# Rescheduling of the up-projection head and tail pairs: order of the seven products, tags of the output-sum tiles, placement of the sums, and program order on the sync DMAs

A Trainium2 kernel in Tile, reviewed for correctness before it was run.

## The reference

~~~python
import math
import jax, jax.numpy as jnp
from jax import lax
import numpy as np
D_MODEL = 1024
BATCH = 1
SEQ = 1024
DEPTH = 1
SSD_HEADS = 16
SSD_HEAD_DIM = 64
SSD_WIDTH = SSD_HEADS * SSD_HEAD_DIM
SSD_GROUPS = 2
SSD_STATE = 128
CONV_WIDTH = 4
CHUNK = 128
CONV_CH = SSD_WIDTH + 2 * SSD_GROUPS * SSD_STATE
ATT_HEADS = 16
ATT_HEAD_DIM = 64
ATT_WIDTH = ATT_HEADS * ATT_HEAD_DIM
Q_BLOCK = 128
MIX_WIDTH = SSD_WIDTH + ATT_WIDTH
IN_SIZES = (SSD_WIDTH, CONV_CH, SSD_HEADS, ATT_WIDTH, ATT_WIDTH, ATT_WIDTH, ATT_HEADS)
IN_WIDTH = sum(IN_SIZES)
D_FF = 4 * D_MODEL
EPS = 1e-5
kernel_name = "hymba_ssd_fox_sqrelu_block"
def rmsnorm(x, w):
    xf = x.astype(jnp.float32)
    y = xf * lax.rsqrt(jnp.mean(xf * xf, axis=-1, keepdims=True) + EPS)
    return (y * w.astype(jnp.float32)).astype(x.dtype)
def causal_dwconv(u, w, b):
    out = lax.conv_general_dilated(
        u, w[:, None, :].astype(u.dtype), window_strides=(1,),
        padding=[(CONV_WIDTH - 1, 0)], dimension_numbers=("NWC", "WIO", "NWC"),
        feature_group_count=u.shape[-1])
    return out + b
def segsum(a):
    cum = jnp.cumsum(a, axis=-1)
    diff = cum[..., :, None] - cum[..., None, :]
    l = a.shape[-1]
    mask = jnp.tril(jnp.ones((l, l), dtype=bool))
    return jnp.where(mask, diff, -jnp.inf)
def ssd_chunked(xh, a, bmat, cmat):
    bsz, T = xh.shape[:2]
    nc = T // CHUNK
    r = SSD_HEADS // SSD_GROUPS
    f32 = jnp.float32
    x = xh.astype(f32).reshape(bsz, nc, CHUNK, SSD_GROUPS, r, SSD_HEAD_DIM)
    a = a.astype(f32).reshape(bsz, nc, CHUNK, SSD_GROUPS, r).transpose(0, 3, 4, 1, 2)
    B = bmat.astype(f32).reshape(bsz, nc, CHUNK, SSD_GROUPS, SSD_STATE)
    C = cmat.astype(f32).reshape(bsz, nc, CHUNK, SSD_GROUPS, SSD_STATE)
    a_cum = jnp.cumsum(a, axis=-1)
    ldec = jnp.exp(segsum(a))
    cb = jnp.einsum("bclgn,bcsgn->bcgls", C, B)
    y_diag = jnp.einsum("bcgls,bgrcls,bcsgrp->bclgrp", cb, ldec, x)
    decay_states = jnp.exp(a_cum[..., -1:] - a_cum)
    states = jnp.einsum("bclgn,bgrcl,bclgrp->bcgrpn", B, decay_states, x)
    chunk_decay = jnp.exp(a_cum[..., -1])
    def step(h, inp):
        s_c, d_c = inp
        return h * d_c[..., None, None] + s_c, h
    h0 = jnp.zeros((bsz, SSD_GROUPS, r, SSD_HEAD_DIM, SSD_STATE), f32)
    _, prev = lax.scan(step, h0, (jnp.moveaxis(states, 1, 0), jnp.moveaxis(chunk_decay, -1, 0)))
    y_off = jnp.einsum("bclgn,cbgrpn,bgrcl->bclgrp", C, prev, jnp.exp(a_cum))
    return (y_diag + y_off).reshape(bsz, T, SSD_HEADS, SSD_HEAD_DIM)
def forgetting_attention(q, k, v, log_f):
    T = q.shape[2]
    scale = 1.0 / math.sqrt(ATT_HEAD_DIM)
    c = jnp.cumsum(log_f, axis=-1)
    outs = []
    for i in range(T // Q_BLOCK):
        qs, qe = i * Q_BLOCK, (i + 1) * Q_BLOCK
        s = jnp.einsum("bhqd,bhkd->bhqk", q[:, :, qs:qe], k[:, :, :qe]).astype(jnp.float32) * scale
        s = s + (c[:, :, qs:qe, None] - c[:, :, None, :qe])
        mask = (qs + jnp.arange(Q_BLOCK))[:, None] >= jnp.arange(qe)[None, :]
        p = jax.nn.softmax(jnp.where(mask, s, -jnp.inf), axis=-1)
        outs.append(jnp.einsum("bhqk,bhkd->bhqd", p.astype(v.dtype), v[:, :, :qe]))
    return jnp.concatenate(outs, axis=2)
def hybrid_mixer(h, w_in, conv_w, conv_b, dt_bias, a_log, d_skip, ssd_norm_w, f_bias, w_out):
    bsz, T, _ = h.shape
    proj = jnp.einsum("btd,de->bte", h, w_in)
    idx = np.cumsum(IN_SIZES)[:-1].tolist()
    z, xbc, dt_raw, q, k, v, f_raw = jnp.split(proj, idx, axis=-1)
    xbc = jax.nn.silu(causal_dwconv(xbc, conv_w, conv_b))
    xs, bm, cm = jnp.split(xbc, [SSD_WIDTH, SSD_WIDTH + SSD_GROUPS * SSD_STATE], axis=-1)
    xs = xs.reshape(bsz, T, SSD_HEADS, SSD_HEAD_DIM)
    bm = bm.reshape(bsz, T, SSD_GROUPS, SSD_STATE)
    cm = cm.reshape(bsz, T, SSD_GROUPS, SSD_STATE)
    dt = jax.nn.softplus(dt_raw.astype(jnp.float32) + dt_bias.astype(jnp.float32))
    A = -jnp.exp(a_log.astype(jnp.float32))
    y = ssd_chunked(xs.astype(jnp.float32) * dt[..., None], A * dt, bm, cm)
    y = y + d_skip.astype(jnp.float32)[:, None] * xs.astype(jnp.float32)
    y = y.reshape(bsz, T, SSD_WIDTH) * jax.nn.silu(z.astype(jnp.float32))
    yg = y.reshape(bsz, T, SSD_GROUPS, SSD_WIDTH // SSD_GROUPS)
    yg = yg * lax.rsqrt(jnp.mean(yg * yg, axis=-1, keepdims=True) + EPS)
    y_ssd = (yg.reshape(bsz, T, SSD_WIDTH) * ssd_norm_w.astype(jnp.float32)).astype(h.dtype)
    heads = lambda t: t.reshape(bsz, T, ATT_HEADS, ATT_HEAD_DIM).transpose(0, 2, 1, 3)
    log_f = jax.nn.log_sigmoid(f_raw.astype(jnp.float32) + f_bias.astype(jnp.float32)).transpose(0, 2, 1)
    o = forgetting_attention(heads(q), heads(k), heads(v), log_f)
    y_att = o.transpose(0, 2, 1, 3).reshape(bsz, T, ATT_WIDTH).astype(h.dtype)
    return jnp.einsum("bte,ed->btd", jnp.concatenate([y_ssd, y_att], axis=-1), w_out)
def setup_inputs(seed: int = 0) -> dict:
    key = jax.random.key(seed)
    ks = jax.random.split(key, 16)
    f32 = jnp.float32
    L = DEPTH
    x = jax.random.normal(ks[0], (BATCH, SEQ, D_MODEL), f32)
    norm_mix_w = 1.0 + 0.01 * jax.random.normal(ks[1], (L, D_MODEL), f32)
    w_in = jax.random.normal(ks[2], (L, D_MODEL, IN_WIDTH), f32) * D_MODEL ** -0.5
    conv_w = jax.random.uniform(ks[3], (L, CONV_WIDTH, CONV_CH), f32, -1.0, 1.0) * CONV_WIDTH ** -0.5
    conv_b = 0.01 * jax.random.normal(ks[4], (L, CONV_CH), f32)
    dt0 = jnp.exp(jax.random.uniform(ks[5], (L, SSD_HEADS), f32, math.log(1e-3), math.log(1e-1)))
    dt_bias = dt0 + jnp.log(-jnp.expm1(-dt0))
    a_log = jnp.log(jax.random.uniform(ks[6], (L, SSD_HEADS), f32, 1.0, 16.0))
    d_skip = 1.0 + 0.01 * jax.random.normal(ks[7], (L, SSD_HEADS), f32)
    ssd_norm_w = 1.0 + 0.01 * jax.random.normal(ks[8], (L, SSD_WIDTH), f32)
    f_bias = jax.random.uniform(ks[9], (L, ATT_HEADS), f32, 1.0, 4.0)
    w_out = jax.random.normal(ks[10], (L, MIX_WIDTH, D_MODEL), f32) * MIX_WIDTH ** -0.5
    norm_mlp_w = 1.0 + 0.01 * jax.random.normal(ks[11], (L, D_MODEL), f32)
    w_up = jax.random.normal(ks[12], (L, D_MODEL, D_FF), f32) * D_MODEL ** -0.5
    w_down = jax.random.normal(ks[13], (L, D_FF, D_MODEL), f32) * D_FF ** -0.5
    norm_final_w = 1.0 + 0.01 * jax.random.normal(ks[14], (D_MODEL,), f32)
    return {"x": x, "norm_mix_w": norm_mix_w, "w_in": w_in, "conv_w": conv_w, "conv_b": conv_b,
            "dt_bias": dt_bias, "a_log": a_log, "d_skip": d_skip, "ssd_norm_w": ssd_norm_w,
            "f_bias": f_bias, "w_out": w_out, "norm_mlp_w": norm_mlp_w, "w_up": w_up,
            "w_down": w_down, "norm_final_w": norm_final_w}
def reference(x, norm_mix_w, w_in, conv_w, conv_b, dt_bias, a_log, d_skip, ssd_norm_w,
              f_bias, w_out, norm_mlp_w, w_up, w_down, norm_final_w):
    h = x
    for l in range(DEPTH):
        h = h + hybrid_mixer(rmsnorm(h, norm_mix_w[l]), w_in[l], conv_w[l], conv_b[l], dt_bias[l],
                             a_log[l], d_skip[l], ssd_norm_w[l], f_bias[l], w_out[l])
        u = jnp.square(jax.nn.relu(jnp.einsum("btd,df->btf", rmsnorm(h, norm_mlp_w[l]), w_up[l])))
        h = h + jnp.einsum("btf,fd->btd", u, w_down[l])
    return rmsnorm(h, norm_final_w)
_first_inputs = setup_inputs
def setup_inputs(seed=0):
    import zlib
    import numpy as np
    out = dict(_first_inputs(seed))
    spreads = {}
    factors = {'norm_mix_w': 5.512,
     'conv_b': 16.973,
     'd_skip': 64.0,
     'ssd_norm_w': 51.944,
     'norm_mlp_w': 34.227,
     'norm_final_w': 32.946}
    for name, (base, spread) in spreads.items():
        noise = np.random.default_rng([zlib.crc32(name.encode()), seed]).standard_normal(out[name].shape)
        drawn = base * np.exp(spread * noise) if base else spread * noise
        out[name] = __import__('jax').numpy.asarray(drawn.astype(out[name].dtype))
    for name, factor in factors.items():
        out[name] = (out[name] * factor).astype(out[name].dtype)
    return out
_narrow_inputs = setup_inputs
def setup_inputs(seed=0):
    out = dict(_narrow_inputs(seed))
    wider = {'d_skip': 12.0, 'ssd_norm_w': 6.1, 'norm_mlp_w': 5.48, 'norm_final_w': 6.46}
    for name, times in wider.items():
        mean = out[name].mean()
        out[name] = (mean + times * (out[name] - mean)).astype(out[name].dtype)
    return out
_drawn_inputs = setup_inputs
def setup_inputs(seed=0):
    import zlib
    import numpy as np
    out = dict(_drawn_inputs(seed))
    spreads = {}
    factors = {}
    for name, (base, spread) in spreads.items():
        noise = np.random.default_rng([zlib.crc32(name.encode()), seed]).standard_normal(out[name].shape)
        drawn = base * np.exp(spread * noise) if base else spread * noise
        out[name] = __import__('jax').numpy.asarray(drawn.astype(out[name].dtype))
    for name, factor in factors.items():
        out[name] = (out[name] * factor).astype(out[name].dtype)
    return out
~~~

## The kernel before

This version passed the check below.

Parts that the change does not touch are left out, as marked.

~~~python
from collections import deque
from contextlib import ExitStack
import concourse.bass as bass
import concourse.tile as tile
from concourse import mybir
from concourse._compat import with_exitstack
from concourse.masks import make_identity
F32 = mybir.dt.float32
F32R = mybir.dt.float32r
BF16 = mybir.dt.bfloat16
AF = mybir.ActivationFunctionType
ALU = mybir.AluOpType
AX = mybir.AxisListType
P = 128
T = 1024
D = 1024
NK = D // P
NT = T // P
SSD_W = 1024
NH = 16
HD = 64
GW = 512
GH = 8
COL_Z = 0
COL_X = 1024
COL_B = 2048
COL_C = 2304
COL_DT = 2560
COL_Q = 2576
COL_K = 3600
COL_V = 4624
COL_F = 5648
FF = 4096
NF = FF // P
EPS = 1e-5
NEG = -1e30
FLOOR = -3e38
STAG = 5
VLAG = 4
# ... lines 40 to 59 left out
):
# ... lines 61 to 66 left out
    yout = out[0]
    kept = set()
    class Ordered:
        def __init__(self, engine, key):
            self.engine, self.key = engine, key
        def __getattr__(self, op):
            call = getattr(self.engine, op)
            def run(*args, **kw):
                i = call(*args, **kw)
                if self.key in kept:
                    tc.keep_in_program_order(i)
                return i
# ... lines 79 to 83 left out
    cp = ctx.enter_context(tc.tile_pool(name="cp", bufs=1))
    mp = ctx.enter_context(tc.tile_pool(name="mp", bufs=1))
    sp = ctx.enter_context(tc.tile_pool(name="sp", bufs=2))
    dp = ctx.enter_context(tc.tile_pool(name="dp", bufs=1, space=bass.MemoryType.DRAM))
    pp = ctx.enter_context(tc.tile_pool(name="pp", bufs=1, space=bass.MemoryType.PSUM))
    BUFS = {"hT": 16, "ws": 2, "w": 6, "q": 12, "v": 4, "p": 4, "p0": 4, "t": 6, "y": 2, "vt": 1}
    PBUFS = {"d": 2, "s": 3, "t": 2, "v": 1}
    def sb(tag, shape, dt, name):
        return mp.tile(shape, dt, name=name, tag=tag, bufs=BUFS[tag])
    def small(shape, tag, name, bufs=4):
        return sp.tile(shape, F32, name=name, tag=tag, bufs=bufs)
    def ps(tag, name):
        return pp.tile([P, 512], F32, name=name, tag=tag, bufs=PBUFS[tag])
# ... lines 97 to 107 left out
    ident = cp.tile([P, P], F32, name="ident")
# ... lines 109 to 116 left out
    causal = cp.tile([P, 512], BF16, name="causal")
    ve.memset(causal[:, 0:384], 0.0)
    ve.tensor_copy(causal[:, 384:512], maskf)
    warm = cp.tile([P, 1], F32, name="warm")
    ve.memset(warm, 0.0)
    ac.activation(warm, warm, AF.Exp)
    prm = cp.tile([P, 84], F32, name="prm")
# ... lines 124 to 136 left out
    mhalf = cp.tile([P, 1], F32, name="mhalf")
# ... lines 138 to 143 left out
    def wload(src, name):
        ws = sb("ws", [P, NK, P], F32, f"ws_{name}")
        if not isinstance(src, (list, tuple)):
            src = [(src, 0, P)]
        for s, a, b in src:
            sy.dma_start(out=ws[:, :, a:b], in_=s)
        return ws
    def wsplit(ws, name, th="w", tl="w"):
        wh = sb(th, list(ws.shape), F32R, f"wh_{name}")
        wl = sb(tl, list(ws.shape), F32R, f"wl_{name}")
        m = ws.shape[1] // 2
        for ix in ((slice(None), slice(0, m)), (slice(None), slice(m, 2 * m))):
            gp.tensor_scalar(out=wh[ix], in0=ws[ix], scalar1=1.0, scalar2=1.0, op0=ALU.mult, op1=ALU.mult)
            ve.tensor_tensor(out=wl[ix], in0=ws[ix], in1=r32(wh[ix]), op=ALU.subtract)
        return wh, wl
    def wcols(w, c0, n=P):
# ... lines 160 to 202 left out
    def gates():
# ... lines 204 to 222 left out
        ve.scalar_tensor_tensor(out=s_t, in0=v_t, scalar=0.0, in1=l_t, op0=ALU.max, op1=ALU.add)
        kept.add("a")
        ac.activation(hdec[:, 0:16], hdec[:, 0:16], AF.Exp)
        kept.discard("a")
        ve.tensor_scalar_mul(hdec[:, 0:16], hdec[:, 0:16], -1.0)
        ve.tensor_tensor(out=v_t, in0=s_t, in1=row(hdec), op=ALU.mult)
        sp_t = cp.tile([P, NT, NH], F32, name="g_sp")
# ... lines 230 to 237 left out
    yT_d = dp.tile([2 * SSD_W, T], F32, name="yT_d")
    def mm(out, lhsT, rhs, start=True, stop=True):
        te.matmul(out, lhsT, rhs, start=start, stop=stop)
    def tr(out, in_, idn):
# ... lines 242 to 248 left out
    def push(prep, body):
        queue.append([list(prep) if prep else [], body])
    def after(n, fn):
        later.append([tick[0] + n, fn])
    def run_later(until):
        due = sorted((x for x in later if x[0] <= until), key=lambda x: x[0])
        later[:] = [x for x in later if x[0] > until]
        for _, fn in due:
# ... lines 257 to 296 left out
    def split_pieces(load, name, w, tag="w", tail=None):
        st = {}
        def first():
            st["s"] = load()
        def half(hf):
            src = st["s"]
            n = src.shape[-1]
            if hf == 0:
# ... lines 305 to 309 left out
            wh, wl = w[-2:]
            if hf == 0 and tail is not None:
                gp.tensor_scalar(
                    out=wh[:, :, n:], in0=tail, scalar1=1.0, scalar2=1.0, op0=ALU.mult, op1=ALU.mult
# ... lines 314 to 323 left out
            low[0].tensor_tensor(out=wl[ix], in0=src[ix], in1=r32(wh[ix]), op=ALU.subtract)
        return [first, lambda: half(0), lambda: half(1)]
    def prep_cols(src, name, w):
        return split_pieces(lambda: wload(src, name), name, w)
    def xbc_job(ct, name, res):
        w = []
        def body():
# ... lines 331 to 348 left out
            for s in (1, 2, 3):
                after(STAG * s, lambda s=s: tap(s))
            after(STAG * 3, last)
        push(prep_cols(wcols(win, COL_X + ct * P), name, w), body)
    def bc_job(g, res):
# ... lines 354 to 388 left out
    gw = sb("t", [P, NK, 32], F32, "gw")
    def z_weights(g, cb, nm0, w, gate=False):
        prep = []
        nk = 3 if gate else 4
        c0 = COL_Z + g * GW + cb * 256
        for k0 in range(0, NK, nk):
# ... lines 395 to 397 left out
            def load(rows=rows, nm=nm, m=m):
                ws = sb("p" if gate else "ws", [P, m, 256], F32, f"ws{nm}")
                sy.dma_start(out=ws, in_=wcols(rows, c0, 256))
                return ws
            prep += split_pieces(load, nm, w, "q" if gate and k0 else "w", gw[:, k0:k0 + m, :] if gate else None)
        return prep
    def z_job(g, cb, tts, z, w=None, gate=False):
        prep = None
        nk = 3 if gate else 4
# ... lines 407 to 410 left out
        def body():
            for tt in tts:
# ... lines 413 to 416 left out
                for k in range(NK):
# ... lines 418 to 420 left out
                    for a, b in ((lh, wh), (lh, wl), (ll, wh)):
                        mm(pd[:, :nw], a, b[:, k % nk, :], n == 0, n == 3 * NK - 1)
                        n += 1
                        if n % 2 == 0 and n < 3 * NK:
                            yield
                zs = z[tt // 2][:, tt % 2, cb * 256:(cb + 1) * 256]
# ... lines 427 to 437 left out
    def ssd_scan(g, res, z, nfill, pre):
# ... lines 439 to 442 left out
        def decay(c, step=0):
# ... lines 444 to 452 left out
            def times():
                ve.tensor_tensor(
                    out=e, in0=e, in1=cbm[:, c, :].unsqueeze(1).to_broadcast([P, GH, P]), op=ALU.mult
                )
            todo = [lambda i=i: heads(i, i + 2) for i in range(0, GH, 2)] + [expo, times]
            for i, fn in enumerate(todo):
                if step and i:
                    after(step * i, fn)
                else:
                    fn()
# ... lines 463 to 493 left out
        for c in range(NT):
            nm = f"{g}_{c}"
            tsl = slice(c * P, (c + 1) * P)
            if c + 1 < NT and c + 1 not in eb:
                decay(c + 1, 4)
            fill(nfill[0])
# ... lines 500 to 503 left out
            if c < NT - 1:
                pa = ps("s", f"pa{nm}")
                mm(pa, bn[:, c, :], xdec.rearrange("p h d -> p (h d)"))
                nxt = sb("t", [P, GW], F32, f"st{nm}")
                if c == 0:
                    ac.copy(nxt, pa)
# ... lines 510 to 545 left out
    def qk_job(h):
        w = []
        def body():
# ... lines 549 to 554 left out
            def done(th, pd):
# ... lines 556 to 565 left out
                def kpart():
# ... lines 567 to 569 left out
                    )
                after(STAG, kpart)
                after(STAG, lambda: dup(q2[0:64, s], q1[0:64, s]))
                after(2 * STAG, lambda: dup(k1[0:64, s], k1[64:128, s]))
            yield from proj_mm(*w, f"qk{h}", done)
            qks[h] = q1, q2, k1, k2
# ... lines 576 to 582 left out
    def v_job(pr):
        w = []
        def body():
# ... lines 586 to 591 left out
            def turn(hf):
# ... lines 593 to 602 left out
                split(0)
                after(STAG, lambda: split(1))
            n = 0
            for _ in proj_mm(*w, f"v{pr}", done):
# ... lines 607 to 609 left out
                yield
            after(VLAG, lambda: turn(1))
            vs[pr] = v2
        push(prep_cols(wcols(win, COL_V + pr * P), f"v{pr}", w), body)
    scores = {}
    part = {}
    def s_bank(h, i, b):
# ... lines 617 to 627 left out
        s = ps("s", f"s{nm}_{b}")
        mm(s[:, :w], q1[:, qs], k1[:, b0:b1], True, False)
        mm(s[:, :w], q2[0:68, qs], k2[0:68, b0:b1], False, True)
        if last:
            ve.tensor_tensor_reduce(
# ... lines 633 to 677 left out
    def pv_step(h, g, j):
# ... lines 679 to 683 left out
        ph, pl, w0 = turned.pop((h, g, j))
        mm(po[:, w0:], v[:, j, :], ph[:, w0:], j == 0, False)
        mm(po[:, w0:], v[:, j, :], pl[:, w0:], False, j == nj - 1)
        if j == nj - 1:
            ob = sb("y", [64, 512], F32, f"ob{h}_{g}")
# ... lines 689 to 696 left out
    EG = 4
    h1 = {}
    def oproj_jobs(eg, row=None):
        w = []
        prep = []
        for e in range(EG):
            ee = eg * EG + e
            def load(ee=ee):
                ws = sb("ws", [P, D], F32, f"wso{ee}")
                sy.dma_start(out=ws, in_=wout[ee * P:(ee + 1) * P, :])
                return ws
            prep += split_pieces(load, f"o{ee}", w, "hT" if eg else ("w", "w", "q", "q")[e])
        yr = {}
        yy = {}
        def yload(th, e):
            ee = eg * EG + e
            yr[th, e] = sb("ws", [P, 512], F32, f"yr{ee}_{th}")
            sy.dma_start(out=yr[th, e], in_=yT_d[ee * P:(ee + 1) * P, th * 512:(th + 1) * 512])
        def ysplit(th, e, tag):
# ... lines 716 to 731 left out
        if eg == 0:
            for e in range(2):
                prep.append(lambda e=e: yload(0, e))
            for e in range(2):
                prep.append(lambda e=e: ysplit(0, e, "v"))
                prep.append(lambda e=e: yload(0, e + 2))
        def ytag(th, e):
            if eg == 0:
# ... lines 740 to 743 left out
        def body():
            wo = [w[2 * e:2 * e + 2] for e in range(EG)]
            for th in range(2):
# ... lines 747 to 752 left out
                for ti in range(4):
# ... lines 754 to 757 left out
                    for dh in range(2):
                        pd = ps("d" if eg in (0, EG - 1) else "ds"[dh], f"po{eg}_{tt}_{dh}")
                        n = 0
                        for e in range(EG):
                            a = ys[e]
                            wh, wl = wo[e]
                            for yi, wt in ((0, wh), (0, wl), (1, wh)):
# ... lines 765 to 769 left out
                                if n < 3 * EG:
                                    yield
                        dst = h1[tt][:, dh * 512:(dh + 1) * 512]
                        ve.tensor_tensor(out=dst, in0=dst, in1=pd, op=ALU.add)
                        if row is not None:
                            row(tt, dh)
# ... lines 776 to 778 left out
    wz = [], []
    prep = [z_weights(0, 0, 0, wz[0]), z_weights(0, 1, 0, wz[1], True)]
    for piece in prep[0][0::3]:
        piece()
# ... lines 783 to 790 left out
    dskip = cp.tile([P, NH], F32, name="dskip")
    sy.dma_start(out=dskip, in_=d_skip[0].partition_broadcast(P))
    hbias = cp.tile([P, 32], F32, name="hbias")
# ... lines 794 to 797 left out
    hsgn = cp.tile([P, 32], F32, name="hsgn")
    ve.memset(hsgn[:, 0:16], 1.0)
    ve.memset(hsgn[:, 16:32], -1.0)
    hdec = cp.tile([P, 32], F32, name="hdec")
# ... lines 802 to 807 left out
    sy.dma_start(out=praw[68:76], in_=norm_mlp_w.rearrange("o (c p) -> (o c) p", p=P))
    kept.update("tvag")
    xscale(0, ve)
    xscale(1, ve)
# ... lines 812 to 823 left out
    for pr in range(4):
# ... lines 825 to 840 left out
        fill(12)
    kept.clear()
    ptr = ps("t", "ptr")
    te.transpose(ptr[:, 0:76], praw, ident[0:76, 0:76])
# ... lines 845 to 860 left out
    cum_d = dp.tile([16, T], F32, name="cum_d")
    sy.dma_start(out=cum_d, in_=cum_t[0:16])
    cq_d = dp.tile([16, 4, T], F32, name="cq_d")
    ck_d = dp.tile([16, 4, T], F32, name="ck_d")
# ... lines 865 to 882 left out
    ce_d = dp.tile([16, NT], F32, name="ce_d")
# ... lines 884 to 886 left out
    cdb = cp.tile([P, NH, NT], F32, name="cdb")
# ... lines 888 to 895 left out
    for nm in ("cum", "ecum", "dec"):
        tq[nm] = cp.tile([P, NT, NH], F32, name=f"tq_{nm}")
# ... lines 898 to 913 left out
    while "3" not in res0:
        fill(1)
    kept.add("t")
    ssd_scan(0, res0, z0, (9, 8, 7), (28,))
    xbc_job(6, "x12", res1)
# ... lines 919 to 948 left out
    own = {}
    for n, st in enumerate(steps):
        c = 2 * width(*st)
        if n + 1 < len(steps):
            c += width(*steps[n + 1])
        for u in plan.get(st, ()):
            c += s_cost(*u)
        own[st] = c
    target = sum(own[st] for st in steps if st[0] == 3) / 12 + 3072
    debt = 0.0
    tp_step(*steps[0])
    for n, st in enumerate(steps):
        h, g, j = st
        if g == 0 and j == 0:
            if h + 2 < NH:
                qk_job(h + 2)
# ... lines 965 to 969 left out
        if n + 1 < len(steps):
            tp_step(*steps[n + 1])
        debt += max(0.0, target - own[st])
        units = plan.get(st, ())
        total = int(debt / 512)
        debt -= 512 * total
        seq = [("s", u) for u in units]
        if j == 4 * g + 3:
            seq = [("v", st)] + seq + [None]
        else:
            seq = seq + [("v", st)]
        parts = len(seq)
        for k, unit in enumerate(seq):
            fill(total * (k + 1) // parts - total * k // parts)
            if unit is not None:
                (s_bank if unit[0] == "s" else pv_step)(*unit[1])
    kept.discard("t")
    drain()
    for eg in range(1, EG - 1):
        oproj_jobs(eg)
    h1_d = dp.tile([T, D], F32, name="h1_d")
    HK = NK // 2
# ... lines 992 to 1000 left out
    def norm_row(tt, dh):
        if tt < NT - 1 and dh == 0:
            return
        if tt not in nts:
            nts[tt] = sb("ws" if tt in (4, 5) else "p", [P, D], F32, f"hn{tt}")
            sq_ss[tt] = small([P, 2], "ss3", f"ss_m{tt}", 8)
        nt, ss = nts[tt], sq_ss[tt]
# ... lines 1008 to 1024 left out
    cc, ta = {}, {}
    def left(j):
        k, i = j // 2, j % 2
        kk = k + HK * i
# ... lines 1029 to 1039 left out
        if hf == 0:
            p22[k] = ps("sssv"[k], f"nt_r{k + HK}")
        for ti in range(2):
            c0 = (k % 2) * 256 + ti * P
            tr(p12[k // 2, hf][:, c0:c0 + P], nts[4 + 2 * hf + ti][:, k * P:(k + 1) * P], ident)
        for ti in range(2):
            c0 = hf * 256 + ti * P
            kk = k + HK
            tr(p22[k][:, c0:c0 + P], nts[4 + 2 * hf + ti][:, kk * P:(kk + 1) * P], ident)
    def right_sums(k, hf):
        sl = slice(hf * 256, (hf + 1) * 256)
        src = p12[k // 2, hf][:, (k % 2) * 256:(k % 2) * 256 + 256]
        if hf == 0:
            ta[k] = sb("q", [P, 2, 512], F32, f"ta{k}")
        ve.scalar_tensor_tensor(
            out=ta[k][:, 0, sl], in0=src, scalar=mlpw(k), in1=cc[k][:, 0, sl], op0=ALU.mult, op1=ALU.subtract
        )
        ac.activation(cc[k][:, 0, sl], src, AF.Copy, scale=mlpw(k))
        ve.scalar_tensor_tensor(
            out=ta[k][:, 1, sl], in0=p22[k][:, sl], scalar=mlpw(k + HK), in1=ta[k][:, 0, sl],
            op0=ALU.mult, op1=ALU.subtract,
        )
    NPAIR = NF // 2
    U = [P, 2, HK, P]
    uraw, uop = {}, {}
    def up_load(p):
        uraw[p] = []
        for hf in range(2):
            ws = sb("v", [P, HK, 2 * P], F32, f"ws_up{p}_{hf}")
            sy.dma_start(out=ws, in_=wcols(wup[hf * 512:(hf + 1) * 512], p * 2 * P, 2 * P))
            uraw[p].append(ws)
        k1, k2 = uraw[p]
        uop[p] = {"a11": k1[:, :, 0:P], "a12": k2[:, :, 0:P], "a22": k2[:, :, P:]}
    def up_add(p, m, thrift=0):
        k1, k2 = uraw[p]
        a11, a21, a12, a22 = k1[:, :, 0:P], k1[:, :, P:], k2[:, :, 0:P], k2[:, :, P:]
        ops = uop[p]
        def add(m, x, y, op, by, into=None):
            ops[m] = sb("p0", [P, HK, P], F32, f"us_{m}_{p}") if into is None else into
            by.tensor_tensor(out=ops[m], in0=x, in1=y, op=op)
        if m == "s1" and thrift == 1:
            add("s1", a21, a22, ALU.add, gp)
        elif m == "s2":
            add("s1", a21, a22, ALU.add, gp)
            add("s2", ops["s1"], a11, ALU.subtract, gp, ops["s1"] if thrift == 1 else None)
        elif m == "s3":
            add("s3", a11, a21, ALU.subtract, gp)
        elif m == "s4":
            add("s4", a12, ops["s2"], ALU.subtract, gp if thrift else ve, ops["s2"] if thrift else None)
    def up_parts(p, m):
        o = sb("w", U, F32R, f"uo_{m}_{p}")
        parts(o, uop[p][m], ve)
        uop[p][m + "o"] = o
    def up_split(p, m, thrift=0):
        up_add(p, m, thrift)
        up_parts(p, m)
    def up_mm(bank, p, m, b, first):
        o = uop[p][m + "o"]
        n = 0
        for k in range(HK):
            g = gq[b][k]
            for x, y in ((0, 0), (0, 1), (1, 0)):
                n += 1
                te.matmul(
                    bank, o[:, x, k, :], g[:, y, :], start=first and n == 1, stop=n == 3 * HK,
                    skip_group_check=True,
                )
    uc_d = [dp.tile([P, 4, 7, P], F32, name=f"uc_d{p}") for p in range(NPAIR)]
    UM = ("a11", "s1", "s3", "s2", "a12", "s4", "a22")
    def v3(ap):
        return ap.rearrange("p (i t) -> p i t", t=P)
    class Up:
        def __init__(self, p, tags="dst", by_ve=False):
            self.p, self.tags, self.by_ve = p, tags, by_ve
            self.bank, self.st = {}, {}
            self.u3 = None
        def prod(self, c, m, b):
            first = c not in self.bank
            if first:
                self.bank[c] = ps(self.tags["abc".index(c)], f"pu_{c}{self.p}")
            up_mm(self.bank[c], self.p, m, b, first)
            return self.bank[c]
        def view(self, m):
            n = UM.index(m)
            j = n // 2
            if j not in self.st:
                self.st[j] = sb(("p", "p", "ws")[(3 * self.p + j) % 3], [P, 4, 2, P], F32, f"uc{self.p}_{j}")
            return self.st[j][:, :, n % 2, :]
        def tmp(self, nm):
            return sb("t", [P, 512], F32, f"u{nm}_{self.p}")
        def act(self, v):
            if self.by_ve:
                ve.scalar_tensor_tensor(out=v, in0=v, scalar=0.0, in1=v, op0=ALU.max, op1=ALU.mult)
            else:
                ac.activation(v, v, AF.Relu)
                ac.activation(v, v, AF.Square)
        def m1(self):
            self.prod("a", "a11", "b11")
        def r1(self):
            self.t1 = sb(("y", "y", "vt")[self.p % 3], [P, 512], F32, f"ut1_{self.p}")
            ac.copy(self.t1, self.bank["a"])
        def m2(self):
            self.prod("a", "a12", "b21")
        def r2(self):
            v = self.view("a11")
            ac.activation(v, v3(self.bank["a"]), AF.Relu)
            ac.activation(v, v, AF.Square)
        def m6(self):
            self.prod("b", "s2", "t2")
        def r6(self):
            self.u2 = self.tmp("u2")
            ve.tensor_tensor(out=self.u2, in0=self.bank["b"], in1=self.t1, op=ALU.add)
        def third(self, bank):
            if self.u3 is None:
                self.u3 = self.tmp("u3")
                ve.tensor_tensor(out=self.u3, in0=bank, in1=self.t1, op=ALU.add)
            else:
                ve.tensor_tensor(out=self.u3, in0=bank, in1=self.u3, op=ALU.add)
                self.act(self.u3)
        def m7(self):
            self.prod("b", "s3", "t3")
        def r7(self):
            self.third(self.bank["b"])
        def m5(self):
            self.prod("c", "s1", "t1")
        def r5(self):
            self.third(self.bank["c"])
        def m4(self):
            self.prod("b", "a22", "t4")
        def r4(self):
            v = self.view("a12")
            ve.tensor_tensor(out=v, in0=v3(self.bank["b"]), in1=v3(self.t1), op=ALU.add)
            self.act(v)
        def m3(self):
            self.prod("c", "s4", "b22")
        def r3(self):
            u2 = self.u2
            ve.tensor_tensor(out=u2, in0=self.bank["c"], in1=u2, op=ALU.add)
            self.act(u2)
        def sums(self, by=gp):
            a21, a22, view = v3(self.u2), v3(self.u3), self.view
            by.tensor_tensor(out=view("s3"), in0=view("a11"), in1=a21, op=ALU.subtract)
            by.tensor_tensor(out=view("s1"), in0=a21, in1=a22, op=ALU.add)
            by.tensor_tensor(out=view("s2"), in0=view("s1"), in1=view("a11"), op=ALU.subtract)
            by.tensor_tensor(out=view("s4"), in0=view("a12"), in1=view("s2"), op=ALU.subtract)
            d = uc_d[self.p]
            for j in range(3):
                sy.dma_start(out=d[:, :, 2 * j:2 * j + 2, :], in_=self.st[j])
            sy.dma_start(out=d[:, :, 6, :], in_=a22)
        def step(self, n):
            getattr(self, f"m{n}")()
            getattr(self, f"r{n}")()
            if n == 3:
                self.sums()
    OP = {1: "a11", 2: "a12", 6: "s2", 7: "s3", 5: "s1", 4: "a22", 3: "s4"}
    def row(tt, dh):
        norm_row(tt, dh)
        if dh == 1 and tt == 3:
            kept.add("g")
            for p in range(2):
                up_load(p)
            for j in range(2 * HK):
                after(24 + 5 * j, lambda j=j: left(j))
            for p in range(2):
                after(25, lambda p=p: up_add(p, "s2", 1))
                after(50, lambda p=p: up_add(p, "s3", 1))
            for n, m in enumerate(("a11", "a12", "s2")):
                for p in range(2):
                    after(34 + 18 * n + 9 * p, lambda p=p, m=m: up_parts(p, m))
            for k in (0, 2):
                after(76 + 4 * k, lambda k=k: [fn(i, 0) for fn in (right_turn, right_sums) for i in (k, k + 1)])
    oproj_jobs(EG - 1, row)
    fill(2 * (EG - 2) * NT * 3 * EG + NT * 3 * EG)
    kept.add("t")
    drain()
    kept.update("tvag")
    u0, u1 = pair = [Up(p, "dts") for p in range(2)]
    tb = {}
    def hi(m, k, src):
        ac.copy(gtile(m, k)[:, 0], src)
    def lo(m, k, src, by=ve):
        o = gq[m][k]
        by.tensor_tensor(out=o[:, 1], in0=src, in1=r32(o[:, 0]), op=ALU.subtract)
    def hi2(k):
        hi("t2", k, ta[k][:, 1, :])
    def lo2(k):
        lo("t2", k, ta[k][:, 1, :])
    def hi1(k):
        hi("t1", k, ta[k][:, 0, :])
    def lo1(k):
        lo("t1", k, ta[k][:, 0, :])
    def sum3(k):
        tb[k] = sb("t", [P, 512], F32, f"tb{k}")
        ve.scalar_tensor_tensor(
            out=tb[k], in0=p22[k], scalar=mlpw(k + HK), in1=cc[k][:, 0, :], op0=ALU.mult, op1=ALU.subtract
        )
        hi("t3", k, tb[k])
    def lo3(k):
        lo("t3", k, tb[k])
    def sum4(k):
        gp.tensor_tensor(out=cc[k][:, 1, :], in0=cc[k][:, 1, :], in1=ta[k][:, 1, :], op=ALU.subtract)
    def hi22(k):
        ac.activation(gtile("b22", k)[:, 0, :], p22[k], AF.Copy, scale=mlpw(k + HK))
    def lo22(k):
        o = gq["b22"][k]
        ve.scalar_tensor_tensor(
            out=o[:, 1, :], in0=p22[k], scalar=mlpw(k + HK), in1=r32(o[:, 0, :]),
            op0=ALU.mult, op1=ALU.subtract,
        )
    u0.m1()
    u0.r1()
    u1.m1()
    up_parts(0, "s3")
    u1.r1()
    up_parts(1, "s3")
    for k in range(HK):
        right_turn(k, 1)
    u0.m2()
    u1.m2()
    right_sums(0, 1)
    hi2(0)
    for k in range(1, HK):
        right_sums(k, 1)
        hi2(k)
        lo2(k - 1)
    u0.r2()
    sum3(0)
    lo2(3)
    u0.m6()
    u1.m6()
    sum3(1)
    lo3(0)
    for k in range(HK):
        sum4(k)
    sum3(2)
    lo3(1)
    u0.r6()
    u1.r2()
    sum3(3)
    lo3(2)
    lo3(3)
    u0.m7()
    hi1(0)
    hi1(1)
    u1.r6()
    u1.m7()
    for p in range(2):
        up_add(p, "s1", 1)
    lo1(0)
    hi22(0)
    lo1(1)
    hi22(1)
    lo22(0)
    lo22(1)
    hi1(2)
    up_parts(0, "s1")
    hi1(3)
    lo1(2)
    lo1(3)
    up_parts(1, "s1")
    u0.m5()
    u1.m5()
    for k in range(HK):
        hi("t4", k, cc[k][:, 1, :])
        lo("t4", k, cc[k][:, 1, :], gp)
    u0.r7()
    u1.r7()
    up_parts(0, "a22")
    u0.r5()
    up_parts(1, "a22")
    u1.r5()
    for p in range(2):
        up_add(p, "s4", 1)
    hi22(2)
    lo22(2)
    hi22(3)
    lo22(3)
    u0.m4()
    u1.m4()
    up_parts(0, "s4")
    u0.r4()
    up_parts(1, "s4")
    u1.r4()
    u0.m3()
    u1.m3()
    kept.clear()
    kept.update("tg")
    u0.r3()
    u1.r3()
    for p in range(2, NPAIR - 2):
        up_load(p)
        u = Up(p)
        for n in (1, 6, 2, 7, 5, 4, 3):
            up_split(p, OP[n])
            u.step(n)
            if p == 2 and n in (6, 4):
                (u0 if n == 6 else u1).sums()
        kept.clear()
    tails = [Up(NPAIR - 2), Up(NPAIR - 1, by_ve=True)]
    for u in tails:
        up_load(u.p)
    for n in (1, 2, 6, 5, 7, 4, 3):
        for u in tails:
            if n == 2:
                up_add(u.p, "s2", 2)
            if OP[n][0] == "a" or n == 5:
                up_parts(u.p, OP[n])
            elif n == 6:
                up_parts(u.p, "s2")
                up_add(u.p, "s4", 2)
            elif n == 7:
                up_split(u.p, "s3", 2)
            else:
                up_parts(u.p, "s4")
        for u in tails:
            getattr(u, f"m{n}")()
            getattr(u, f"r{n}")()
    CP = 2
    NCH = NPAIR // CP
    draw, dop, us_in = {}, {}, {}
    acc = {}
    wring = ["hT"] * 14 + ["w"] * 6 + ["ws"] * 2
    uring = ["q"] * 8 + ["p"] * 2
    nd, nu = [0], [0]
    def down_load(p):
        draw[p] = []
        for f in range(2):
            ws = sb("v", [P, D], F32, f"wsd{p}_{f}")
            sy.dma_start(out=ws, in_=wdown[(2 * p + f) * P:(2 * p + f + 1) * P, :])
            draw[p].append(ws)
    def down_split(p):
        f1, f2 = draw[p]
        b11, b12, b21, b22 = f1[:, 0:512], f1[:, 512:], f2[:, 0:512], f2[:, 512:]
        src = {"b11": b11, "b21": b21, "b22": b22}
        def add(m, x, y, op):
            src[m] = sb("t", [P, 512], F32, f"ds_{m}_{p}")
            gp.tensor_tensor(out=src[m], in0=x, in1=y, op=op)
        def out(m):
            o = sb(wring[nd[0] % len(wring)], [P, 2, 512], F32R, f"do_{m}_{p}")
            nd[0] += 1
            if p == 0:
                parts(o, src[m], ve)
            else:
                hb = ps("v" if p < CP else "s", f"hb_{m}_{p}")
                ac.copy(hb.bitcast(F32R), src[m])
                ac.copy(o[:, 0], src[m])
                ve.tensor_tensor(out=o[:, 1], in0=src[m], in1=hb, op=ALU.subtract)
            dop[p, m] = o
        out("b11")
        add("t1", b12, b11, ALU.subtract)
        out("t1")
        add("t3", b22, b12, ALU.subtract)
        out("t3")
        add("t2", b22, src["t1"], ALU.subtract)
        out("t2")
        out("b21")
        out("b22")
        add("t4", b21, src["t2"], ALU.subtract)
        out("t4")
    def down_in(c, i):
        for a, b in ((0, 4), (4, 7)):
            for p in range(c * CP, (c + 1) * CP):
                o = sb(uring[nu[0] % len(uring)], [P, 2, b - a, P], F32R, f"ui{p}_{i}_{a}")
                nu[0] += 1
                sy.dma_start(out=r32(o[:, 1]), in_=uc_d[p][:, i, a:b])
                ac.copy(o[:, 0], r32(o[:, 1]))
                gp.tensor_tensor(out=o[:, 1], in0=r32(o[:, 1]), in1=r32(o[:, 0]), op=ALU.subtract)
                us_in[p, i, a // 4] = o
    def down_mm(c, i):
        last = c == NCH - 1
        def prod(bank, m, b, first):
            j = UM.index(m)
            n, total = 0, 3 * CP
            for p in range(c * CP, (c + 1) * CP):
                w = dop[p, b]
                u = us_in[p, i, j // 4]
                for x, y in ((0, 0), (0, 1), (1, 0)):
                    n += 1
                    te.matmul(
                        bank, u[:, x, j % 4, :], w[:, y, :], start=first and n == 1,
                        stop=n == total, skip_group_check=True,
                    )
        def read(bank, dst):
            ve.tensor_tensor(out=dst, in0=dst, in1=bank, op=ALU.add)
        h11, h12 = h1[i][:, 0:512], h1[i][:, 512:]
        h21, h22 = h1[i + 4][:, 0:512], h1[i + 4][:, 512:]
        nm = f"{c}_{i}"
        ba = ps("d", f"pn_a{nm}")
        prod(ba, "a11", "b11", True)
        read(ba, h11)
        bb = ps("t" if c or i else "s", f"pn_b{nm}")
        prod(bb, "s1", "t1", True)
        read(bb, h22)
        bc = ps("d", f"pn_c{nm}")
        prod(bc, "s3", "t3", True)
        read(bc, h22)
        prod(ba, "s2", "t2", False)
        if c == 0:
            acc[i] = sb("p0", [P, 512], F32, f"acc{i}")
            ac.copy(acc[i], ba)
        elif not last:
            read(ba, acc[i])
        if c == NCH - 2:
            for dst in (h22, h12, h21):
                gp.tensor_tensor(out=dst, in0=dst, in1=acc[i], op=ALU.add)
        if last:
            for dst in (h22, h12, h21):
                read(ba, dst)
        bd = ps("v", f"pn_d{nm}")
        prod(bd, "a12", "b21", True)
        read(bd, h11)
        prod(bb, "s4", "b22", False)
        read(bb, h12)
        if last:
            final(i)
        prod(bc, "a22", "t4", False)
        read(bc, h21)
        if last:
            final(i + 4)
    def final(tt):
        sq = sb("hT", [P, D], F32, f"fsq{tt}")
        ss = small([P, 2], "ss2", f"ss_f{tt}")
        for hf in (1, 0) if tt >= 4 else (0, 1):
            sl = slice(hf * 512, (hf + 1) * 512)
            ac.activation(sq[:, sl], h1[tt][:, sl], AF.Square, accum_out=ss[:, hf:hf + 1])
        gp.tensor_tensor(out=ss[:, 0:1], in0=ss[:, 0:1], in1=ss[:, 1:2], op=ALU.add)
        rs = rstd_of(ss[:, 0:1], D, f"f{tt}")
        for hf in range(2):
            sl = slice(hf * 512, (hf + 1) * 512)
            if hf == 0 or tt == NT - 1:
                ve.scalar_tensor_tensor(
                    out=sq[:, sl], in0=h1[tt][:, sl], scalar=rs, in1=wfb[:, sl], op0=ALU.mult, op1=ALU.mult
                )
            else:
                ac.activation(sq[:, sl], h1[tt][:, sl], AF.Copy, scale=rs)
                gp.tensor_tensor(out=sq[:, sl], in0=sq[:, sl], in1=wfb[:, sl], op=ALU.mult)
            (sy, ac)[hf if tt == NT - 1 else 0].dma_start(out=yout[tt * P:(tt + 1) * P, sl], in_=sq[:, sl])
    for p in range(CP):
        down_load(p)
        down_split(p)
    h1 = {}
    for i in range(4):
        if i < 2:
            down_in(0, i)
        if i == 2:
            for u in tails:
                u.sums(ve)
        for tt in (i, i + 4):
            h1[tt] = sb(("hT", "q", "q", "p")[i], [P, D], F32, f"h1b_{tt}")
            sy.dma_start(out=h1[tt], in_=h1_d[tt * P:(tt + 1) * P, :])
    wfb = None
    slots = [(c, i) for c in range(NCH) for i in range(4)]
    for n, (c, i) in enumerate(slots):
        if c + 1 < NCH and i % 2 == 0:
            down_load((c + 1) * CP + i // 2)
        if wfb is None and c == NCH - 1:
            wfb = sb("v", [P, D], F32, "wfb")
            sy.dma_start(out=wfb, in_=norm_final_w.partition_broadcast(P))
        down_mm(c, i)
        if n + 2 < len(slots):
            down_in(*slots[n + 2])
        if c + 1 < NCH and i % 2 == 1:
            down_split((c + 1) * CP + i // 2)
_INS = [
    "x", "norm_mix_w", "w_in", "conv_w", "conv_b", "dt_bias", "a_log", "d_skip", "ssd_norm_w",
    "f_bias", "w_out", "norm_mlp_w", "w_up", "w_down", "norm_final_w",
]
_OUTS = [((1, 1024, 1024), "float32")]
def kernel(**inputs):
    import numpy as _np
    import concourse.bacc as _bacc
    import concourse.tile as _tile
    from concourse import mybir as _mybir
    from concourse.bass_utils import run_bass_kernel_spmd as _run
    nc = _bacc.Bacc("TRN2", target_bir_lowering=False, num_devices=1)
    arrays, args = {}, []
    for name in _INS:
        a = _np.ascontiguousarray(inputs[name])
        arrays[f"in_{name}_dram"] = a
        args.append(
            nc.dram_tensor(f"in_{name}_dram", a.shape, _mybir.dt.from_np(a.dtype), kind="ExternalInput").ap()
        )
    for i, (shape, dtype) in enumerate(_OUTS):
        dt = _mybir.dt.from_np(_np.dtype(dtype))
        args.append(nc.dram_tensor(f"out_{i}_dram", shape, dt, kind="ExternalOutput").ap())
    with _tile.TileContext(nc) as tc:
        tile_hymba_block(tc, *args)
    r = _run(nc, [arrays], core_ids=[0])
    got = tuple(r.results[0][f"out_{i}_dram"] for i in range(len(_OUTS)))
    return got[0]
~~~

## The change

The change shortens the stretch where the Strassen–Winograd up projection hands over to the down projection. In the first two pairs it prepares the `a22` and `s4` operands earlier and interleaves `m4`, `m3` and their reads, and it moves `u0.sums` to VectorE. The last two pairs put one of their sum tiles in tag `q`, and their `sums` run behind the first two `down_mm` calls instead of holding up the `h1` loads. Sync DMAs are held in program order over this stretch so that the loads the down projection needs first are issued first.

~~~diff
--- before.py
+++ after.py
@@ -1108,10 +1108,10 @@
     UM = ("a11", "s1", "s3", "s2", "a12", "s4", "a22")
     def v3(ap):
         return ap.rearrange("p (i t) -> p i t", t=P)
     class Up:
-        def __init__(self, p, tags="dst", by_ve=False):
-            self.p, self.tags, self.by_ve = p, tags, by_ve
+        def __init__(self, p, tags="dst", by_ve=False, sums_in="p"):
+            self.p, self.tags, self.by_ve, self.sums_in = p, tags, by_ve, sums_in
             self.bank, self.st = {}, {}
             self.u3 = None
         def prod(self, c, m, b):
             first = c not in self.bank
@@ -1122,9 +1122,9 @@
         def view(self, m):
             n = UM.index(m)
             j = n // 2
             if j not in self.st:
-                self.st[j] = sb(("p", "p", "ws")[(3 * self.p + j) % 3], [P, 4, 2, P], F32, f"uc{self.p}_{j}")
+                self.st[j] = sb(("p", self.sums_in, "ws")[j], [P, 4, 2, P], F32, f"uc{self.p}_{j}")
             return self.st[j][:, :, n % 2, :]
         def tmp(self, nm):
             return sb("t", [P, 512], F32, f"u{nm}_{self.p}")
         def act(self, v):
@@ -1198,9 +1198,9 @@
             kept.add("g")
             for p in range(2):
                 up_load(p)
             for j in range(2 * HK):
-                after(24 + 5 * j, lambda j=j: left(j))
+                after(22 + 6 * j, lambda j=j: left(j))
             for p in range(2):
                 after(25, lambda p=p: up_add(p, "s2", 1))
                 after(50, lambda p=p: up_add(p, "s3", 1))
             for n, m in enumerate(("a11", "a12", "s2")):
@@ -1298,45 +1298,47 @@
     lo1(3)
     up_parts(1, "s1")
     u0.m5()
     u1.m5()
+    up_parts(0, "a22")
+    up_parts(1, "a22")
+    for p in range(2):
+        up_add(p, "s4", 1)
+    u0.r7()
+    u1.r7()
     for k in range(HK):
         hi("t4", k, cc[k][:, 1, :])
         lo("t4", k, cc[k][:, 1, :], gp)
-    u0.r7()
-    u1.r7()
-    up_parts(0, "a22")
     u0.r5()
-    up_parts(1, "a22")
+    u0.m4()
     u1.r5()
-    for p in range(2):
-        up_add(p, "s4", 1)
     hi22(2)
     lo22(2)
     hi22(3)
     lo22(3)
-    u0.m4()
-    u1.m4()
     up_parts(0, "s4")
     u0.r4()
+    u1.m4()
+    u0.m3()
     up_parts(1, "s4")
     u1.r4()
-    u0.m3()
     u1.m3()
     kept.clear()
     kept.update("tg")
     u0.r3()
+    u0.sums(ve)
     u1.r3()
     for p in range(2, NPAIR - 2):
         up_load(p)
         u = Up(p)
         for n in (1, 6, 2, 7, 5, 4, 3):
             up_split(p, OP[n])
             u.step(n)
-            if p == 2 and n in (6, 4):
-                (u0 if n == 6 else u1).sums()
+            if p == 2 and n == 7:
+                u1.sums()
         kept.clear()
-    tails = [Up(NPAIR - 2), Up(NPAIR - 1, by_ve=True)]
+    kept.add("s")
+    tails = [Up(NPAIR - 2, sums_in="q"), Up(NPAIR - 1, by_ve=True, sums_in="q")]
     for u in tails:
         up_load(u.p)
     for n in (1, 2, 6, 5, 7, 4, 3):
         for u in tails:
@@ -1480,11 +1482,8 @@
     h1 = {}
     for i in range(4):
         if i < 2:
             down_in(0, i)
-        if i == 2:
-            for u in tails:
-                u.sums(ve)
         for tt in (i, i + 4):
             h1[tt] = sb(("hT", "q", "q", "p")[i], [P, D], F32, f"h1b_{tt}")
             sy.dma_start(out=h1[tt], in_=h1_d[tt * P:(tt + 1) * P, :])
     wfb = None
@@ -1495,10 +1494,14 @@
         if wfb is None and c == NCH - 1:
             wfb = sb("v", [P, D], F32, "wfb")
             sy.dma_start(out=wfb, in_=norm_final_w.partition_broadcast(P))
         down_mm(c, i)
+        if n < 2:
+            tails[n].sums(ve)
         if n + 2 < len(slots):
             down_in(*slots[n + 2])
+        if n == 4:
+            kept.discard("s")
         if c + 1 < NCH and i % 2 == 1:
             down_split((c + 1) * CP + i // 2)
 _INS = [
     "x", "norm_mix_w", "w_in", "conv_w", "conv_b", "dt_bias", "a_log", "d_skip", "ssd_norm_w",
~~~

## The check

The check is the build for the chip, then a run in the instruction-level simulator with its race detector on. The run must end, and the outputs must be finite and agree with the reference within bounds. The ways it can end:

A. it passes
B. a data race: two accesses to the same memory (SBUF, PSUM or DRAM) that nothing orders, a PSUM bank conflict among them
C. a semaphore race: a wait that different increments can meet, or an increment or clear that is not ordered with a wait and can change what the wait sees
D. deadlock or hang: instructions wait on each other for ever, whether the build finds the cycle, the simulator stops, or the run times out
E. NaN or inf turns up in an output or on the way
F. wrong values: finite, but they differ from the reference by more than the check allows
G. a read of memory that was never written or still holds another tile's data, or an access out of bounds
H. the build refuses the kernel: no space, an operand or instruction that the hardware rules do not allow, or a check of the builder such as low-precision accumulation
I. the chip stops the program with an error

## The review, before the run

**Reordered head pairs.** `u0` and `u1` each own one bank per letter (`d`, `t`, `s`), and only the first product into a bank carries `start`.
- `b` collects m6, m7, m4. `r7` still precedes `m4` and `r4` follows it, in both pairs.
- `c` collects m5, m3. `r5` precedes `m3` and `r3` follows it. `third` still sees r7 before r5.
- `t4` is complete before `u0.m4()`, and `b22[2..3]` before `u0.m3()`. `up_add(p, "s4", 1)` precedes both `up_parts(p, "s4")`.
- PE order stays m4, m4, m3, m3. Order within `w` is unchanged (s1, s1, a22, a22, s4, s4), and each request follows the product that frees its slot.

These are safe even with `tvag` in program order.

**`left` at `22 + 6 * j`.** The last call is at 64. `nts[6]`, which needs a `p` slot back from `nts[0..3]`, comes about 72 ticks after row 3 (24 per row). `right_turn` starts at 76. Safe.

**`u0.sums(ve)` and `u1.sums()`.** In `p`, `uc0_0, uc1_0, uc0_1, uc2_0` fill four slots. `uc1_1` then needs `u0`'s DMAs, which come earlier in the code. `ws` is freed before `uc2_2` and `uc3_2`. Safe.

**Tail tiles, tags `t` and `q`.** `u2` and `u3` of both tails hold four of six `t` slots. `down_split` can live on two: t3 is freed for t2, then t1 for t4. In `q`, eight `ui` tiles and four `h1b` tiles make 12. `uc14_1` gets a slot once `down_mm(0,0)` has consumed its four `ui` tiles. Safe. Every `uc` and `h1b` tile is 4096 bytes per partition, so sizes fit.

**Tail tiles, tag `p`: the place of least trust.** `BUFS` gives `p` four slots.
1. `view("a11")` in `r2` of the two tails puts `uc14_0` and `uc15_0` in `p`. Each is held until its own `sums` has issued `sy.dma_start(out=d[:, :, 2 * j:2 * j + 2, :], in_=self.st[j])`.
2. The `h1` loop puts `h1b_3` and `h1b_7` in `p`, and they stay live to the end. All four slots are now taken.
3. Trip n=0 runs `down_mm(0,0)`, then `tails[0].sums(ve)`, which frees `uc14_0`. It then runs `down_in(0,2)`.
4. `down_in(0,0)` and `down_in(0,1)` used `nu` 0 to 7. `down_in(0,2)` takes 8 to 11, and `uring[8]` and `uring[9]` are both `"p"`. `ui0_2_0` gets the slot of `uc14_0`. `ui1_2_0` needs a fifth slot.
5. The only slot that can still come free is `uc15_0`'s. Its release is a sync DMA in `tails[1].sums(ve)`, at n=1, later in the code.

Out-of-order issue on the sync queue could escape this: the two `q` tiles of `down_in(0,2)` could load, `uc15_1` could follow in `q`, and the tail DMAs could run ahead.

But `kept.add("s")` is in force until `if n == 4: kept.discard("s")`. The load of `ui1_2_0` must then issue before the store that frees its slot, and the store cannot pass the load. That is a cycle, and the slot scheduler would find it at build.

The old version ran both `sums` at `i == 2`, before `h1b_3` and before any `p` entry of `uring`, so it had no such wait.

The one open point is that the lines building `sy` are not shown. If `sy` is not an `Ordered` wrapper with key `"s"`, the hold does nothing and the kernel can schedule. Adding and discarding that key without defining it suggests that it exists.

**Numerics and races.** The arithmetic is the same; only engine and order change. Tile still tracks the `uc_d` store-to-load dependences, and pairs 14 and 15 are read only at c=7.

Chances: A 0.17, B 0.01, C 0.01, D 0.76, E 0.005, F 0.015, G 0.01, H 0.015, I 0.005.

Forecast: D

## The result

The version deadlocked.

~~~text
DeadlockException: Deadlock detected!
Tile ui1_2_0_13181 (needed by I-13182, InstDMACopy from kernel.py::75) is waiting for a slot of tag 'p' of pool 'mp' (bufs=4); all of that tag's slots are held by h1b_3_13106, h1b_7_13108, uc15_0_12794, ui0_2_0_13177.
If the tiles on a line above must be live at the same time, raise bufs= for their tag or give some of them another tag.
  line 1528, in kernel: with _tile.TileContext(nc) as tc:
~~~

## The repair

A later version passed the same check. Against the failing version:

~~~diff
--- before.py
+++ after.py
@@ -1103,33 +1103,33 @@
                 te.matmul(
                     bank, o[:, x, k, :], g[:, y, :], start=first and n == 1, stop=n == 3 * HK,
                     skip_group_check=True,
                 )
     uc_d = [dp.tile([P, 4, 7, P], F32, name=f"uc_d{p}") for p in range(NPAIR)]
     UM = ("a11", "s1", "s3", "s2", "a12", "s4", "a22")
     def v3(ap):
         return ap.rearrange("p (i t) -> p i t", t=P)
     class Up:
-        def __init__(self, p, tags="dst", by_ve=False, sums_in="p"):
-            self.p, self.tags, self.by_ve, self.sums_in = p, tags, by_ve, sums_in
+        def __init__(self, p, tags="dst", by_ve=False, homes=("p", "p", "ws")):
+            self.p, self.tags, self.by_ve, self.homes = p, tags, by_ve, homes
             self.bank, self.st = {}, {}
             self.u3 = None
         def prod(self, c, m, b):
             first = c not in self.bank
             if first:
                 self.bank[c] = ps(self.tags["abc".index(c)], f"pu_{c}{self.p}")
             up_mm(self.bank[c], self.p, m, b, first)
             return self.bank[c]
         def view(self, m):
             n = UM.index(m)
             j = n // 2
             if j not in self.st:
-                self.st[j] = sb(("p", self.sums_in, "ws")[j], [P, 4, 2, P], F32, f"uc{self.p}_{j}")
+                self.st[j] = sb(self.homes[j], [P, 4, 2, P], F32, f"uc{self.p}_{j}")
             return self.st[j][:, :, n % 2, :]
         def tmp(self, nm):
             return sb("t", [P, 512], F32, f"u{nm}_{self.p}")
         def act(self, v):
             if self.by_ve:
                 ve.scalar_tensor_tensor(out=v, in0=v, scalar=0.0, in1=v, op0=ALU.max, op1=ALU.mult)
             else:
                 ac.activation(v, v, AF.Relu)
                 ac.activation(v, v, AF.Square)
@@ -1331,19 +1331,19 @@
         up_load(p)
         u = Up(p)
         for n in (1, 6, 2, 7, 5, 4, 3):
             up_split(p, OP[n])
             u.step(n)
             if p == 2 and n == 7:
                 u1.sums()
         kept.clear()
     kept.add("s")
-    tails = [Up(NPAIR - 2, sums_in="q"), Up(NPAIR - 1, by_ve=True, sums_in="q")]
+    tails = [Up(NPAIR - 2, homes=("p", "q", "p")), Up(NPAIR - 1, by_ve=True, homes=("ws", "q", "ws"))]
     for u in tails:
         up_load(u.p)
     for n in (1, 2, 6, 5, 7, 4, 3):
         for u in tails:
             if n == 2:
                 up_add(u.p, "s2", 2)
             if OP[n][0] == "a" or n == 5:
                 up_parts(u.p, OP[n])
             elif n == 6:
~~~

## Why

**The demand on tag `p`.** `BUFS` gives `p` four slots. In code order, the claims and releases around the handover in the failing version are these.

1. The tails loop reaches `r2`, where the Relu into `v = self.view("a11")` is the first write of `uc14_0` and `uc15_0`. With `sb(("p", self.sums_in, "ws")[j], ...)` both go to `p`.
2. The `h1` loop at `i == 3` takes `p` for `h1b_3` and `h1b_7`. They are the residual rows and stay live through the last `down_mm` calls. All four slots are now taken.
3. Slot trip n=0 runs `down_mm(0, 0)`, then `tails[n].sums(ve)` for pair 14. Its stores free `uc14_0`.
4. Still at n=0, `down_in(*slots[n + 2])` is `down_in(0, 2)`. The two earlier calls used `nu` 0 to 7, so its first two tiles take `uring[8]` and `uring[9]`, both `"p"`. `ui0_2_0` takes the freed slot and `ui1_2_0` finds none.
5. At n=1, later in the code, `tails[1].sums(ve)` would store and release `uc15_0`.

The waiter, the load of `ui1_2_0`, therefore stands before the release of the holder `uc15_0`. The load waits for that release. The tool's four holders, `h1b_3`, `h1b_7`, `uc15_0` and `ui0_2_0`, are exactly this count.

**Why the release cannot come first.** `kept.add("s")` is in force until n=4. Pair 15's stores are sync DMAs and cannot pass the load of `ui1_2_0`.

The sums cannot even finish. They first write `uc15_1` in `q`, after `ui0_2_4` and `ui1_2_4` in the order of that tag. The loads of those two follow `ui1_2_0` on the same held queue.

The message places the waiting DMA at `kernel.py::75`. By the printed line counts that is `i = call(*args, **kw)` inside `Ordered`, so the `sy` load does go through the wrapper.

The old version had no such wait. It ran both `sums` at `i == 2`, before `h1b_3`, `h1b_7` and the first `p` entry of `uring`.

**The repair.** `homes=("ws", "q", "ws")` for pair 15 moves `uc15_0` out of `p`. `homes=("p", "q", "p")` for pair 14 moves `uc14_2` from `ws` into `p`, because `ws` has two slots and pair 15 now fills both.

Before n=0, `p` holds `uc14_0`, `uc14_2`, `h1b_3` and `h1b_7`. `tails[0].sums(ve)` releases the first two, and `ui0_2_0` and `ui1_2_0` take them. Every release `p` needs now precedes the claim in code order.

The next `p` claims come from `down_in(1, 0)` at n=2, with `nu` 18 and 19. They reuse those slots after `down_mm(0, 2)` has read them.

In `ws`, the first later claim is the last output of `down_split(2)` at n=1, `wring[20]`. It stands after `tails[1].sums(ve)`.

This cures the fault: the hold on the sync queue remains and the cycle is gone. The `homes` parameter and `self.homes[j]` only carry the choice. The default `("p", "p", "ws")` leaves every other pair as it was, and the `q` tiles of the tails are unchanged. The repair does not touch the reordered head pairs, the `left` ticks or `u0.sums(ve)`, and they pass with it.

**Not settled.** The construction of `sy`, its key included, is not printed. Whether the failing version would schedule without the sync hold was not run. Running both tail `sums` at n=0, before `down_in(0, 2)`, would also put the releases first; not run.

## On a chip

The build stopped with the deadlock, so no program reached a chip. Had the sync queue been given this order, the load would have waited for a store behind it in the same queue and the kernel would have hung: "DMA: Bandwidth & Descriptors" in the Trainium skill says that a DMA's semaphore wait is held on the issuing sequencer before dispatch. Nothing shown ran it.

## The review in hindsight

The review named both the fault and the letter. The deciding step was its count on tag `p`: two tail tiles plus "`h1b_3` and `h1b_7`" fill four slots, `uring[8]` and `uring[9]` ask for two more at n=0, and `tails[0].sums(ve)` frees only one. It named `ui1_2_0` as the waiter, and its count leaves exactly the four holders that the tool printed.

It then asked whether out-of-order issue could escape, and closed that with `kept.add("s")` standing until n=4. It marked the wiring of `sy` as its one open point. The message's `kernel.py::75` later showed that the load goes through `Ordered`.

The step that the store cannot pass the load is right. The sums of pair 15 are also blocked earlier, because `uc15_1` follows `ui0_2_4` and `ui1_2_4` in tag `q`, and their loads are held behind `ui1_2_0`. The review touches this only in its paragraph on a possible escape.

## What to carry to other kernels

When a change moves the last use of a tile later, recount its tag's slots from that point on: list the claims in code order and check that enough releases stand before each one, with ring lists such as `uring` indexed by real counter values. When a queue is also held in program order, a load that waits for a slot must not stand before the store on the same queue that frees it. When two claims fall in the first trip, two releases split over two trips are not worth two releases in the first; in the repair here both `p` tiles come free in the same `sums` call, before the two claims.
